# A change to a kernel

A Trainium2 kernel in raw Bass. Each change is traced through the code before it is run; then its result is given, and at the end why.

## The inputs

From the reference program:

~~~python
D_MODEL = 1024
BATCH = 1
SEQ = 256
DEPTH = 1
ATTN_HEADS = 8
ATTN_HD = 64
ATTN_WIDTH = ATTN_HEADS * ATTN_HD
DILATED_PATTERNS = ((128, 1), (512, 4), (2048, 16))
ATTN_BLOCK = 128
DN_HEADS = 4
DN_KD = 128
DN_VD = 128
DN_QK_WIDTH = DN_HEADS * DN_KD
DN_V_WIDTH = DN_HEADS * DN_VD
DN_CONV_DIM = 2 * DN_QK_WIDTH + DN_V_WIDTH
CONV_K = 4
DN_CHUNK = 64
D_MIX = ATTN_WIDTH + DN_V_WIDTH
IN_SPLITS = (ATTN_WIDTH, 2 * ATTN_WIDTH, 3 * ATTN_WIDTH,
             3 * ATTN_WIDTH + DN_CONV_DIM,
             3 * ATTN_WIDTH + DN_CONV_DIM + DN_V_WIDTH,
             3 * ATTN_WIDTH + DN_CONV_DIM + DN_V_WIDTH + DN_HEADS)
IN_COLS = 3 * ATTN_WIDTH + DN_CONV_DIM + DN_V_WIDTH + 2 * DN_HEADS
N_EXPERTS = 32
TOP_K = 4
D_EXPERT = 1024
SWIGLU_LIMIT = 7.0
SWIGLU_ALPHA = 1.702
MOE_BLOCK = 128
NORM_EPS = 1e-6
DEPTH_2 = 2
CHUNK = 64
Q_BLOCK = 128
A_HEADS = 8
A_HEAD_DIM = 64
A_WIDTH = A_HEADS * A_HEAD_DIM
IDX_HEADS = 8
IDX_DIM = 64
TOPK_MAX = 256
B_HEADS = 8
B_V = 64
def setup_inputs(seed=0):
    out = dict(first_inputs(seed))
    for name, value in second_inputs(seed + 1).items():
        if name != "x":
            out[name + "_2"] = value
    return out
def setup_inputs(seed=0):
    import zlib
    import numpy as np
    out = dict(_drawn_inputs(seed))
    spreads = {}
    factors = {'b_router': 3.273,
     'b1': 5.229,
     'b2': 7.308,
     'rel_bias_2': 3.538,
     'a_q_norm_2': 8.0,
     'a_k_norm_2': 8.0,
     'b_cq_norm_2': 8.0,
     'b_ckv_norm_2': 8.0,
     'b_q_norm_2': 8.0,
     'b_k_norm_2': 8.0,
     'b_gate_2': 8.0,
     'conv_b_2': 4.269}
    for name, (base, spread) in spreads.items():
        noise = np.random.default_rng([zlib.crc32(name.encode()), seed]).standard_normal(out[name].shape)
        drawn = base * np.exp(spread * noise) if base else spread * noise
        out[name] = __import__('jax').numpy.asarray(drawn.astype(out[name].dtype))
    for name, factor in factors.items():
        out[name] = (out[name] * factor).astype(out[name].dtype)
    return out
~~~

## The kernel

This version passes the check below. Parts that the changes do not touch are left out, as marked.

~~~python
from contextlib import ExitStack
import numpy as np
import concourse.bass as bass
from concourse import mybir
F32 = mybir.dt.float32
BF16 = mybir.dt.bfloat16
I32 = mybir.dt.int32
ALU = mybir.AluOpType
ACT = mybir.ActivationFunctionType
AX_X = mybir.AxisListType.X
P = 128
T = 256
TT = T // P
D = 1024
KT = D // P
# ... lines 16 to 18 left out
AH, AHD = 8, 64
AW = AH * AHD
# ... lines 21 to 27 left out
MAXB = T // SLOTS
NOV = T * TOPK // (SLOTS + 1)
# ... lines 30 to 32 left out
IDX_SCALE = float(8 ** -0.5 * IDH ** -0.5)
# ... lines 34 to 40 left out
REL = 2 * T
# ... lines 42 to 44 left out
class Plan:
    def __init__(self):
        self.bank, self.nth, self.at, self.used, self.n = [], [], {}, [0] * 8, 0
    def add(self, name, count):
        self.at[name] = len(self.bank)
# ... lines 50 to 52 left out
            self.bank.append(b)
            self.nth.append(self.used[b])
            self.used[b] += 1
    def __call__(self, name, i=0):
        g = self.at[name] + i
# ... lines 58 to 64 stand in the diff
        p.add(name, n)
    for lv in range(4):
        p.add(f"bx{lv}", 2)
# ... lines 68 to 74 stand in the diff
    p = Plan()
    for name, n in (("hT", 4), ("cv", 1), ("qi", 2), ("m1", 2), ("m2", 2), ("kiT", 1), ("ix0", 2), ("ix1", 4),
                    ("aq", 2), ("ak", 2), ("cqT", 2), ("ckvT", 1), ("av", 2), ("uq", 4), ("qaT", 2), ("kaT", 2),
                    ("ukv", 4), ("g0", 2), ("qbT", 4), ("kbT", 4), ("as0", 2), ("g1", 2), ("as1", 4), ("g2", 2),
                    ("at0", 2), ("ao0", 1), ("bs0", 2), ("g3", 2), ("at1", 4), ("ao1", 1), ("bs1", 4), ("bt0", 2),
# ... lines 80 to 83 left out
def constants():
    p = np.arange(P)[:, None]
    f = np.arange(P)[None, :]
    s = np.arange(T)[None, :]
# ... lines 88 to 98 left out
    for qt in range(TT):
# ... lines 100 to 107 left out
    ang = np.arange(T, dtype=np.float32)[:, None] * inv[None, :].astype(np.float32)
# ... lines 109 to 113 left out
    parts["ev"] = (be % NE)[:, None]
    parts["blk"] = np.arange(16)[None, :] + 0 * p
    parts["rep"] = (p % NE == np.arange(NE)[None, :])
    r = np.arange(REL) - (T - 1)
# ... lines 118 to 120 left out
    bucket = np.where(r > 0, 16, 0) + np.where(n < 8, n, large)
    parts["bucket"] = (np.arange(P)[:, None] == bucket[None, :])
    where, at, cols = {}, 0, []
# ... lines 124 to 129 left out
class Banks:
    def __init__(self, plan, banks, full, free, base=None, lap=None):
        self.plan, self.banks, self.f, self.e = plan, banks, full, free
# ... lines 133 to 139 left out
    def bank(self, name, i=0):
        return self.banks[self.plan(name, i)[0]]
    def room(self, name, i=0):
        b, n = self.count(name, i)
        return self.e[b], n
    def full(self, name, i=0):
        return self.f[self.plan(name, i)[0]]
    def ready(self, name, i=0):
        b, n = self.count(name, i)
        return self.f[b], n + 1
    def free(self, name, i=0):
        return self.e[self.plan(name, i)[0]]
    def taken(self, name, i=0):
        b, n = self.count(name, i)
        return self.e[b], n + 1
    def all_taken(self, *jobs, room=None):
# ... lines 156 to 160 left out
        if room is not None:
            b, at = self.plan(*room)
# ... lines 163 to 166 left out
FLAGS = [
# ... lines 168 to 174 left out
    "soft", "abx0", "abx", "gexp", "gb",
    "zx",
    "rr_in", "rr", "kqn",
    "dmat", "e_mat", "pq", "bmat",
    "vb", "oss", "ors", "dno",
    "top", "gate_e", "picked",
    "ov_hot",
    "rel_out", "rel_in",
    "b12_in", "norm_in",
    "acc_f",
    "st",
]
MFLAGS = [
    "sel", "x_f", "xe",
    "pgt_f", "pgt",
# ... lines 190 to 210 left out
def build_program(nc, A, consts, out):
# ... lines 212 to 215 left out
    with ctx:
# ... lines 217 to 225 left out
        hTbuf = sb("hTbuf", KT * T)
        hT = split(hTbuf[:], KT)
        biasbuf = sb("biasbuf", 8 * (P + T))
        normw = [sb(f"normw{i}", D) for i in range(2)]
        arena = sb("arena", 16800)
# ... lines 231 to 237 stand in the diff
        over_in = [sem(f"over_in{s}") for s in range(RING)]
        full = [sem(f"bank_full{b}") for b in range(8)]
        free = [sem(f"bank_free{b}") for b in range(8)]
        slot_in = [sem(f"slot_in{s}") for s in range(RING)]
        B = Banks(J, banks, full, free)
        def c(name, rows=P):
            at, n = CW[name]
            return con[0:rows, at:at + n]
# ... lines 246 to 252 left out
        def area(at, n):
            return arena[:, at:at + n]
# ... lines 255 to 261 left out
        ab = split(tiny(16), TT)
# ... lines 263 to 271 left out
        thin = tiny(16)
# ... lines 273 to 286 left out
        expo = [area(13312, 8 * P), hbuf[:, 0:8 * T]]
# ... lines 288 to 295 left out
        order = [("qk", 1, 0), ("qk", 3, 1), ("dq", 1, 3), ("dq", 3, 4), ("dq", 5, 5), ("v", 1, 2), ("z", 1, 6)]
        for nm, i, cc in order:
            load1(CH, A["w_in"][0, :, cc * CH:(cc + 1) * CH], (nm, i))
        load1(2 * DH, A["w_in"][0, :, 7 * CH:IN1], ("ab", 0))
# ... lines 300 to 304 left out
        ada_at = [[n for n, load in enumerate(loads1) if load[2] == (f"ag{g}", 0)][0] for g in range(3)]
        in_at, wo_at = ada_at[0] + 4, N1 - 2
# ... lines 307 to 312 left out
        def modulate(v, then, sh, nw, job, count):
            shift, scale = mod[:, 3 * sh * D:(3 * sh + 1) * D], mod[:, (3 * sh + 1) * D:(3 * sh + 2) * D]
            v.wait_ge(*B.taken(*job))
            then(v.scalar_tensor_tensor(out=scale, in0=scale, scalar=1.0, in1=normw[nw][:], op0=ALU.add, op1=ALU.mult))
            v.wait_ge(S["rs"], count)
            for tt in range(TT):
                then(v.scalar_tensor_tensor(out=h[:, tt, :], in0=x[:, tt, :], scalar=rs[:, tt:tt + 1], in1=scale,
# ... lines 320 to 324 left out
        def ada_t(pe, g):
            pe.wait_ge(*B.room(f"ag{g}"))
            rows, ws = B.bank(f"ag{g}"), []
            for i in range(4):
                w, landed = w1_slot(ada_at[g] + i)
# ... lines 330 to 336 left out
            for i in range(4):
                j = 4 * g + i
                ins = pe.matmul(rows[32 * i:32 * i + 32, :], ident[0:12, j:j + 1].to_broadcast([12, 32]), badr[0:12, :],
                                start=False, stop=True)
            ins.then_inc(B.full(f"ag{g}"), 1)
            for due in B.all_taken((f"ag{g}", 1), room=(f"ad{g}", 0)):
                pe.wait_ge(*due)
            for i in range(4):
                if i:
                    pe.wait_ge(*B.room(f"ad{g}", i))
                pe.matmul(B.bank(f"ad{g}", i)[:], ident[:, 32 * i:32 * i + 1].to_broadcast([P, P]), ada_rows, start=True,
                          stop=True).then_inc(B.full(f"ad{g}", i), 1)
        def ada_s(act, g):
            act.wait_ge(*B.ready(f"ag{g}"))
            act.activation(ada_rows, B.bank(f"ag{g}")[:], ACT.Copy).then_inc(B.free(f"ag{g}"), 1)
            for i in range(4):
                act.wait_ge(*B.ready(f"ad{g}", i))
                act.activation(mod[:, (4 * g + i) * CH:(4 * g + i + 1) * CH], B.bank(f"ad{g}", i)[:], ACT.Copy)\
                   .then_inc(B.free(f"ad{g}", i), 1)
        jobs1 = [("s0", "t0", "o0"), ("s1", "t1", "o1")]
        def soften_v(v, then, B, S, jobs, qt, scale, mask, buf, amax, bias=None):
            nk = P * (qt + 1)
            nh = CH // nk
            p4 = split(buf, 8)
            for j in range(8 // nh):
                v.wait_ge(*B.ready(jobs[0], j))
                hs = slice(j * nh, (j + 1) * nh)
                add = bias[:, hs, :] if bias is not None else mask.unsqueeze(1).to_broadcast([P, nh, nk])
# ... lines 365 to 368 left out
            if bias is not None:
                then(v.tensor_tensor(p4, p4, mask.unsqueeze(1).to_broadcast([P, 8, nk]), ALU.add))
            then(v.tensor_reduce(amax, p4, AX_X, ALU.max))
            v.tensor_scalar(amax, amax, -scale, None, ALU.mult).then_inc(S["attn_m"], 1)
        def count_v(v, then, S, qt, call, times, buf, den):
            nk = P * (qt + 1)
# ... lines 375 to 378 left out
        def result_v(v, then, B, S, jobs, call, dst, den, flag="attn_e"):
# ... lines 380 to 393 left out
        def turned_s(act, B, jobs, qt, PT):
            for j in range(2 * (qt + 1)):
                act.wait_ge(*B.ready(jobs[1], j))
                act.activation(PT[:, j * CH:(j + 1) * CH], B.bank(jobs[1], j)[:], ACT.Copy).then_inc(B.free(jobs[1], j), 1)
        def scores_t(pe, B, jobs, qt, ready, q, k):
            nk = P * (qt + 1)
# ... lines 400 to 402 left out
            for j in range(8 // nh):
                if j:
                    pe.wait_ge(*B.room(jobs[0], j))
# ... lines 406 to 408 left out
                ins.then_inc(B.full(jobs[0], j), 1)
        def values_t(pe, B, S, jobs, qt, call, val, buf, PT, flag="attn_e"):
            p4 = split(buf, 8)
            pe.wait_ge(S[flag], call + 1)
            for j in range(2 * (qt + 1)):
                pe.wait_ge(*B.room(jobs[1], j))
# ... lines 415 to 418 left out
                ins.then_inc(B.full(jobs[1], j), 1)
# ... lines 420 to 426 left out
            ins.then_inc(B.full(jobs[2]), 1)
# ... lines 428 to 431 left out
        def out_of_psum(act, name, n, dst):
            for j in range(n):
                act.wait_ge(*B.ready(name, j))
                act.activation(dst(j), B.bank(name, j)[:], ACT.Copy).then_inc(B.free(name, j), 1)
        def to_features(pe, B, name, src, kts=KT):
            for j in range((kts + 1) // 2):
                pe.wait_ge(*B.room(name, j))
# ... lines 439 to 442 left out
                ins.then_inc(B.full(name, j), 1)
        def feature_major(pe, B, name, j, w, first):
            pe.wait_ge(*B.room(name, j))
# ... lines 446 to 449 left out
            ins.then_inc(B.full(name, j), 1)
        def token_major(pe, B, name, j, xs, ws, kts, width=CH):
            pe.wait_ge(*B.room(name, j))
            for k in range(kts):
                ins = pe.matmul(B.bank(name, j)[:, 0:width], xs(k), ws(k), start=(k == 0), stop=(k == kts - 1))
            ins.then_inc(B.full(name, j), 1)
# ... lines 456 to 486 left out
        def delta_v(v, then):
            v.wait_ge(*B.taken("ab"))
# ... lines 489 to 506 left out
            v.tensor_tensor(Kt, Kt, qk_r[:, 8:16].unsqueeze(2).to_broadcast([P, 8, P]), ALU.mult).then_inc(S["kqn"], 1)
# ... lines 508 to 578 left out
            then(v.tensor_tensor(O, O, o_r.unsqueeze(2).to_broadcast([P, 8, P]), ALU.mult))
# ... lines 580 to 582 left out
        def delta_s(act):
            act.wait_ge(*B.taken("ab"))
            act.activation(beta, ab[:, :, 0:4], ACT.Exp, scale=-1.0)
            act.activation(nega, alog, ACT.Exp)
            act.wait_ge(S["soft"], 1)
            act.activation(sp_c, sp_b, ACT.Exp, scale=-1.0).then_inc(S["abx0"], 1)
            act.wait_ge(S["abx0"], 1)
            act.activation(sp_d, sp_c, ACT.Ln, bias=1.0).then_inc(S["abx"], 1)
            for j in range(6):
                act.wait_ge(*B.ready("tm", j))
                act.activation(tile4((Qt, Kt, Vt)[j // 2], j % 2), b4("tm", j), ACT.Copy).then_inc(B.free("tm", j), 1)
# ... lines 594 to 597 left out
            act.activation(Am, Am, ACT.Exp, scale=-1.0)
            act.activation(DTm, DTm, ACT.Exp).then_inc(S["dmat"], 1)
            ada_s(act, 2)
            for j in range(4):
                act.wait_ge(*B.ready("fm", j))
                act.activation(tile4((QTn, KTn)[j // 2], j % 2), b4("fm", j), ACT.Copy).then_inc(B.free("fm", j), 1)
            for nm, dst in (("aT", (AT,)), ("p2", (P2, P2T)), ("p4", (P4,))):
                for j in range(2 * len(dst)):
                    act.wait_ge(*B.ready(nm, j))
                    act.activation(tile4(dst[j // 2], j % 2), b4(nm, j), ACT.Copy).then_inc(B.free(nm, j), 1)
            for lv in range(4):
                for j in range(2):
                    act.wait_ge(*B.ready(f"bx{lv}", j))
                    act.activation(tile4(T1, j), b4(f"bx{lv}", j), ACT.Copy).then_inc(B.free(f"bx{lv}", j), 1)
            for nm, dst in (("u0", tile4(Vnew, 0)), ("u1", tile4(Vnew, 1)), ("wT", WT), ("st", St)):
                act.wait_ge(*B.ready(nm))
                act.activation(dst, b4(nm), ACT.Copy).then_inc(B.free(nm), 1)
        def delta_t(pe):
            def four(name, i, one, tt):
                pe.wait_ge(*B.room(name, i))
                for hd in range(4):
                    ins = one(b4(name, i)[:, hd, :], 4 * tt + hd)
                ins.then_inc(B.full(name, i), 1)
# ... lines 621 to 629 left out
            pe.wait_ge(*B.room("gc"))
# ... lines 631 to 633 left out
            pe.matmul(gb[:, 8:12], c("ones"), gdec[:, 0, :], start=True, stop=True).then_inc(B.full("gc"), 1)
            for tt in range(TT):
                four("row", tt, lambda out, u: pe.matmul(out, gdec[:, u // 4, u % 4:u % 4 + 1].to_broadcast([P, P]),
# ... lines 637 to 705 left out
        topn = route(2)
        flagc, posc = route(1)[0:NB3, :], route(1)[0:NB3, :]
        hot = route(16)[0:NB3, :]
        esel = route(48)[0:NE, :]
# ... lines 710 to 716 stand in the diff
        ysb = area(6 * CH, CH)
        psel = split(area(7 * CH, 2 * SLOTS), 2)
        pgate = split(area(7 * CH + 128, 2 * P), 2)
        pgt = [split(area(8 * CH + 256 * i, 2 * P), 2) for i in range(2)]
# ... lines 721 to 725 left out
        def moe_v(v, then):
# ... lines 727 to 741 left out
            v.tensor_tensor(lg, split(B.bank("rt")[:, 0:2 * NE], 2), brt.unsqueeze(1).to_broadcast([P, 2, NE]), ALU.add)\
# ... lines 743 to 748 left out
            v.tensor_scalar(topn.unsqueeze(2), top8[:, :, 0:1], -1.0, None, ALU.mult).then_inc(S["top"], 1)
# ... lines 750 to 753 left out
            v.tensor_copy(sel3.rearrange("p t (b e) -> p t b e", b=MAXB - 1),
                          sel.unsqueeze(2).to_broadcast([P, 2, MAXB - 1, NE])).then_inc(S["picked"], 1)
# ... lines 756 to 759 left out
            then(v.tensor_tensor(gatet[:, :, 0:NE], eg, gden.unsqueeze(2).to_broadcast([P, 2, NE]), ALU.mult))
# ... lines 761 to 768 left out
            for b in range(MAXB - 1):
                v.tensor_scalar(r3[:, :, b * NE:(b + 1) * NE], rankt[:, :, 0:NE], float(-SLOTS * (b + 1)), None, ALU.add)
# ... lines 771 to 775 left out
            v.wait_ge(*B.ready("ev"))
            v.tensor_copy(ovi[0:1, 0:15], B.bank("ev")[0:1, 0:15])
            v.tensor_copy(ovi[0:1, 15:16], B.bank("ev")[0:1, 32:33]).then_inc(B.free("ev"), 1)
            v.wait_ge(*B.ready("r3T"))
            v.tensor_copy(r3T[0:NB3], split(B.bank("r3T")[0:NB3, :], 4)).then_inc(B.free("r3T"), 1)
            v.wait_ge(*B.ready("ovc"))
            oc = B.bank("ovc")
            v.tensor_copy(rankt[:, :, NE:NBLK], split(oc[:, 0:32], 2)[:, :, 0:NOV])
            v.tensor_copy(gatet[:, :, NE:NBLK], split(oc[:, 32:64], 2)[:, :, 0:NOV])
# ... lines 785 to 792 stand in the diff
                v.tensor_scalar(psel[:, tt, :], c("slot")[:, 0:SLOTS], rankt[:, tt, bass.ds(i, 1)], None, ALU.is_equal)
                v.tensor_scalar(pgate[:, tt, :], c("slot"), rankt[:, tt, bass.ds(i, 1)], gatet[:, tt, bass.ds(i, 1)],
                                ALU.is_equal, ALU.mult)
            v.tensor_copy(bsel[par], esel[:, bass.ds(i, 1)].to_broadcast([NE, SLOTS])).then_inc(F["sel"], 1)
        def swiglu_v(v, F, n):
# ... lines 798 to 854 left out
        def moe_s(act):
            act.wait_ge(S["x_new"], 1)
            mean_squares(act, 1)
            out_of_psum(act, "h2T", 4, lambda j: hT[:, 2 * j:2 * j + 2, :].rearrange("p a b -> p (a b)"))
# ... lines 859 to 862 left out
            def xe_s(F, n):
                act.wait_ge(F["x_f"], n + 1)
                act.activation(xe, split(XB[:], KT), ACT.Copy).then_inc(F["xe"], 1)
            def exp_s(F, n):
                act.wait_ge(F["g_in"], n + 1)
                act.activation(eb, gb_, ACT.Exp, scale=-ALPHA).then_inc(F["g_exp"], 1)
            def out_s(F, n):
                act.wait_ge(F["at_f"], n + 1)
                act.activation(aT, YB[:].rearrange("p (q g s) -> p q g s", q=4, g=2), ACT.Copy).then_inc(F["aT"], 1)
                act.wait_ge(F["y_f"], n + 1)
                act.activation(ysb, YB[:], ACT.Copy).then_inc(F["ysb"], 1)
# ... lines 874 to 890 left out
        def moe_t(pe):
# ... lines 892 to 895 left out
            pe.wait_ge(*B.room("rt"))
            for tt in range(TT):
                for k in range(KT):
                    ins = pe.matmul(B.bank("rt")[:, tt * NE:(tt + 1) * NE], hT[:, k, tt * P:(tt + 1) * P], wrt[:, k, :],
                                    start=(k == 0), stop=(k == KT - 1))
            ins.then_inc(B.full("rt"), 1)
            pe.wait_ge(S["picked"], 1)
            pe.wait_ge(*B.room("rk"))
# ... lines 904 to 906 left out
            pe.matmul(bk[:, NE:2 * NE], c("ones"), sel[:, 0, :], start=False, stop=True).then_inc(B.full("rk"), 1)
            pe.wait_ge(*B.room("cnt"))
            for tt in range(TT):
                ins = pe.matmul(B.bank("cnt")[0:NB3, 0:1], sel3[:, tt, :], c("ones")[:, 0:1], start=(tt == 0), stop=(tt == 1))
            ins.then_inc(B.full("cnt"), 1)
            pe.wait_ge(*B.taken("cnt"))
            pe.wait_ge(*B.room("pos"))
            pe.matmul(B.bank("pos")[0:NB3, 0:1], c("before", NB3)[:, 0:NB3], flagc, start=True, stop=True)\
              .then_inc(B.full("pos"), 1)
            pe.wait_ge(S["ov_hot"], 1)
            pe.wait_ge(*B.room("ev"))
            pe.matmul(B.bank("ev")[0:1, 0:16], c("ev", NB3), hot, start=True, stop=True)
            pe.matmul(B.bank("ev")[0:1, 32:33], flagc, c("ones", NB3)[:, 0:1], start=True, stop=True)\
              .then_inc(B.full("ev"), 1)
            pe.wait_ge(*B.room("r3T"))
            for i, m in enumerate((r3, g3)):
                for tt in range(TT):
                    ins = pe.transpose(B.bank("r3T")[0:NB3, (2 * i + tt) * P:(2 * i + tt + 1) * P], m[:, tt, :], ident)
            ins.then_inc(B.full("r3T"), 1)
            pe.wait_ge(*B.taken("r3T"))
            pe.wait_ge(*B.room("ovc"))
# ... lines 928 to 936 stand in the diff
                pe.matmul(ACC[b][:], zeros[:, 0:P], zeros[:, P:P + CH], start=True, stop=False, skip_group_check=True)
            def weights(i, ch):
                s = (N1 + ch) % RING
                return slot(s).rearrange("p (k n) -> p k n", k=4), (slot_in[s], 16 * (per_slot[s] + 1) + 16 * i)
# ... lines 941 to 1040 left out
        def expert_chunk(e, ch):
            rows = slice((ch % 2) * CH, (ch % 2 + 1) * CH)
            if ch < 4:
                src = A["w1"][0, e, rows, (ch // 2) * D:(ch // 2 + 1) * D]
            else:
                src = A["w2"][0, e, rows, :]
            return src.rearrange("(k p) n -> p k n", p=P)
        def later_sync(sp):
            sp.wait_ge(S["x_new"], 1)
# ... lines 1050 to 1064 stand in the diff
                s = (N1 + ch) % RING
                return s, slot(s).rearrange("p (k n) -> p k n", k=4)
            with sp.Fori(1, NE) as e:
                for ch in range(RING):
                    s, dst = views(ch)
                    sp.wait_ge(M[readers[ch]], e)
                    sp.dma_start(dst, expert_chunk(e, ch)).then_inc(slot_in[s], 16)
            sp.wait_ge(*B.taken("ev"))
            nov = sp.value_load(ovi[0:1, 15:16], min_val=0, max_val=NOV)
            with sp.Fori(0, NOV) as j:
                with sp.If(j < nov):
                    e = sp.value_load(ovi[0:1, bass.ds(j, 1)], min_val=0, max_val=NE - 1)
# ... lines 1077 to 1090 left out
        score = [area(12800, P), area(12928, T)]
        swork = [area(13184, P), area(13312, T)]
        selm = [area(13568, P), area(13696, T)]
        kiT = area(13952, T)
# ... lines 1095 to 1107 left out
        cqT, ckvT = split(area(7 * D, 3 * T), 3), split(area(11776, 2 * T), 2)
# ... lines 1109 to 1116 left out
        expo2 = [area(8 * D, 8 * P), hbuf[:, 0:8 * T]]
        PT2 = extra(4 * D, 8 * T)
        mtmp = [area(7 * D + CH * i, CH) for i in range(2)]
        mT = split(extra(0, 2 * D), KT)
        actT = split(extra(0, FT * T), FT)
        yval, ygat, fe = ([area(CH * (3 * i + k), CH) for i in range(2)] for k in range(3))
        bias_t = [split(biasbuf[:, 0:8 * P], 8), split(biasbuf[:, 8 * P:8 * P + 8 * T], 8)]
# ... lines 1124 to 1161 left out
        def layer_banks(l):
            return Banks(JL, banks, full, free, J.used, l)
        jobs2 = {nm: [(f"{nm}s{qt}", f"{nm}t{qt}", f"{nm}o{qt}") for qt in range(TT)] for nm in "ab"}
        NPAR = 11
        def layer_params(sp, l):
            cr = A["conv_w_2"][l].rearrange("j (a n) -> (j a) n", n=P)
            for dst, src in ((normw[1][:], A["norm_mix_2"][l].partition_broadcast(P)),
# ... lines 1169 to 1171 left out
                             (w_cq, A["b_cq_norm_2"][l].partition_broadcast(P)),
                             (w_ckv, A["b_ckv_norm_2"][l].partition_broadcast(P)),
                             (w_aq, A["a_q_norm_2"][l].partition_broadcast(P)),
                             (w_ak, A["a_k_norm_2"][l].partition_broadcast(P)),
                             (w_bq, A["b_q_norm_2"][l].partition_broadcast(P)),
                             (w_bk, A["b_k_norm_2"][l].partition_broadcast(P)),
                             (gate_rows[0:4, :], A["b_gate_2"][l].rearrange("(a n) -> a n", n=CH))):
                sp.dma_start(dst, src).then_inc(L["in"], 16)
        def layers_sync(sp):
            sp.wait_ge(S["acc_f"], 1)
            layer_params(sp, 0)
            with sp.Fori(0, LAYERS) as l:
                BL = layer_banks(l)
                for n, (kts, width, srcs, reader) in enumerate(loads2):
# ... lines 1186 to 1193 left out
                    else:
                        bank = JL(name, i)[0]
                        sp.wait_ge(full[bank], BL.value(bank, 0))
                    w = width // len(srcs)
                    for i, src in reversed(list(enumerate(srcs))):
                        sp.dma_start(view[:, :, i * w:(i + 1) * w], src(l).rearrange("(k p) n -> p k n", p=P))\
                          .then_inc(landed, 16)
                    if n == RING2 - 1:
                        sp.wait_ge(L["x_new"], 2 * l + 1)
                        sp.dma_start(normw[0][:], A["norm_ffn_2"][l].partition_broadcast(P)).then_inc(L["in_ffn"], 16)
# ... lines 1204 to 1235 left out
        def layers_v(v):
            with v.Fori(0, LAYERS) as l:
# ... lines 1238 to 1247 left out
                for qt in range(TT):
                    nk = P * (qt + 1)
# ... lines 1250 to 1285 left out
                for r in range(SELK // 8):
                    src = score if r == 0 else swork
# ... lines 1288 to 1299 left out
                for at, m, w in ((0, q16, w_aq), (16, k16, w_ak)):
                    then(v.tensor_tensor(m, m, st_r[:, at:at + 16].unsqueeze(2).to_broadcast([P, 16, 64]), ALU.mult))
                    v.tensor_tensor(m, m, w.unsqueeze(1).to_broadcast([P, 16, 64]), ALU.mult).then_inc(L["an_q"], 1)
# ... lines 1303 to 1336 left out
                for at, m, w in ((0, q16, w_bq), (16, k16, w_bk)):
                    then(v.tensor_tensor(m, m, bst_r[:, at:at + 16].unsqueeze(2).to_broadcast([P, 16, BQK]), ALU.mult))
                    v.tensor_tensor(m, m, w.unsqueeze(1).to_broadcast([P, 16, BQK]), ALU.mult).then_inc(L["bn"], 1)
# ... lines 1340 to 1351 left out
                v.wait_ge(S["rel_in"], 16 * 2 * TT)
# ... lines 1353 to 1419 left out
        def layers_s(act):
            with act.Fori(0, LAYERS) as l:
# ... lines 1422 to 1427 left out
                def copy(name, n, dst, width=CH, f=ACT.Copy, scale=1.0):
                    for j in range(n):
                        act.wait_ge(*BL.ready(name, j))
                        act.activation(dst(j), BL.bank(name, j)[:, 0:width], f, scale=scale).then_inc(BL.free(name, j), 1)
# ... lines 1432 to 1437 left out
                for j in range(2):
# ... lines 1439 to 1442 left out
                    act.activation(m1[:, j, :], pb[:, 0:M1], ACT.Copy).then_inc(BL.free("m1", j), 1)
# ... lines 1444 to 1455 left out
                def turned(name, dst, kts):
                    for j in range((kts + 1) // 2):
                        k = min(2, kts - 2 * j)
                        act.wait_ge(*BL.ready(name, j))
                        act.activation(dst[:, 2 * j:2 * j + k, :].rearrange("p a b -> p (a b)"), BL.bank(name, j)[:, 0:k * T],
                                       ACT.Copy).then_inc(BL.free(name, j), 1)
# ... lines 1462 to 1479 left out
                for j in range(4):
# ... lines 1481 to 1485 left out
                    act.activation(kb[:, tt, half * 384:(half + 1) * 384].rearrange("p (h e) -> p h e", h=4)[:, :, 0:64],
                                   pb[:, :, 0:64], ACT.Copy).then_inc(BL.free("ukv", j), 1)
                gates_s(0)
                for name, dst in (("qbT", qbT), ("kbT", kbT)):
                    for j in range(4):
                        act.wait_ge(*BL.ready(name, j))
                        act.activation(dst[0:BQK, 2 * j:2 * j + 2, :].rearrange("p a b -> p (a b)"),
                                       BL.bank(name, j)[0:BQK, :], ACT.Copy).then_inc(BL.free(name, j), 1)
# ... lines 1494 to 1509 left out
                for i in range(UPC):
                    for part, y in enumerate((yval[i % 2], ygat[i % 2])):
# ... lines 1512 to 1515 left out
                        for k in range(2):
                            m = part * FT + 2 * i + k
                            ins = act.activation(split(y, 2)[:, k, :], pb[:, k, :], ACT.Identity,
                                                 scale=conv_cols[:, 88 + m:89 + m], bias=conv_cols[:, 132 + m:133 + m])
                        ins.then_inc(L["yconv"], 1)
                    act.wait_ge(*BL.taken("up", 2 * i + 1))
                    act.activation(fe[i % 2], ygat[i % 2], ACT.Exp, scale=-1.0).then_inc(L["fexp"], 1)
        def layers_t(pe):
            with pe.Fori(0, LAYERS) as l:
# ... lines 1525 to 1545 left out
                pe.wait_ge(*BL.room("cv"))
                for i in range(2):
                    ins = pe.transpose(BL.bank("cv")[:, 88 * i:88 * i + 88], conv_rows[i][0:88, :], ident[0:88, 0:88])
                ins.then_inc(BL.full("cv"), 1)
                wait_taken("hT", 4)
# ... lines 1551 to 1556 left out
                pe.wait_ge(*BL.room("kiT"))
                for tt in range(TT):
                    ins = pe.transpose(BL.bank("kiT")[:, tt * P:(tt + 1) * P], kidup[:, tt, :], ident)
                ins.then_inc(BL.full("kiT"), 1)
                wait_taken("kiT", 1)
                wait_taken("qi", 2)
                for qt in range(TT):
                    nk = P * (qt + 1)
                    nh = CH // nk
                    for j in range(8 // nh):
                        pe.wait_ge(*BL.room(f"ix{qt}", j))
                        for i in range(nh):
                            hd = head(j * nh + i)
                            lo = 64 * (hd % 2)
                            ins = pe.matmul(BL.bank(f"ix{qt}", j)[:, i * nk:(i + 1) * nk],
                                            qiT[lo:lo + 64, hd // 2, qt * P:(qt + 1) * P], kiT[lo:lo + 64, 0:nk],
                                            start=True, stop=True)
                        ins.then_inc(BL.full(f"ix{qt}", j), 1)
                def gates_t(i):
                    w = weights()
                    for tt in range(TT):
                        pe.wait_ge(*BL.room(f"g{i}", tt))
                        for k in range(KT):
                            pe.matmul(BL.bank(f"g{i}", tt)[:], hT[:, k, tt * P:(tt + 1) * P], w[:, k, :], start=(k == 0),
                                      stop=False)
                        pe.matmul(BL.bank(f"g{i}", tt)[:], ident[0:4, i:i + 1].to_broadcast([4, P]), gate_rows[0:4, :],
                                  start=False, stop=True).then_inc(BL.full(f"g{i}", tt), 1)
                def scores(n):
                    qt, nk = n % 2, P * (n % 2 + 1)
                    if n < 2:
                        scores_t(pe, BL, jobs2["a"][qt], qt, [("qaT", 2), ("kaT", 2), ("av", 2)],
                                 lambda hd: qaT[64 * (hd % 2):64 * (hd % 2) + 64, hd // 2, qt * P:(qt + 1) * P],
                                 lambda hd: kaT[64 * (hd % 2):64 * (hd % 2) + 64, hd // 2, 0:nk])
                    else:
                        scores_t(pe, BL, jobs2["b"][qt], qt, [("qbT", 4), ("kbT", 4), ("ukv", 4)],
                                 lambda hd: qbT[0:BQK, hd, qt * P:(qt + 1) * P], lambda hd: kbT[0:BQK, hd, 0:nk])
                def values(n):
                    val = va if n < 2 else vb
                    values_t(pe, BL, L, jobs2["ab"[n // 2]][n % 2], n % 2, 4 * l + n,
# ... lines 1596 to 1603 left out
                tokens("uq", weights(), 3, src=cqT, widths=(CH, 256))
# ... lines 1605 to 1608 left out
                tokens("ukv", weights(), 2, src=ckvT, widths=(CH, CH))
                gates_t(0)
                pe.wait_ge(L["bn"], 2 * l + 2)
                for name, src in (("qbT", qb), ("kbT", kb)):
                    for j in range(4):
                        pe.wait_ge(*BL.room(name, j))
                        for i in range(4):
                            hd, tt = 2 * j + i // 2, i % 2
                            ins = pe.transpose(BL.bank(name, j)[0:BQK, i * P:(i + 1) * P], src[:, tt, hd * BQK:(hd + 1) * BQK],
                                               ident)
                        ins.then_inc(BL.full(name, j), 1)
# ... lines 1620 to 1632 left out
                tokens("pa", weights(), 4, src=yaT, widths=(CH, CH))
# ... lines 1634 to 1637 left out
                tokens("pb", weights(), 4, src=ybT, widths=(CH, CH))
# ... lines 1639 to 1641 left out
                for half in range(2):
                    tokens("wo", weights(), KT, src=mT, at=2 * half)
# ... lines 1644 to 1650 left out
                for j in range(4):
                    pe.wait_ge(*BL.room("dn", j))
                for i in range(DNC):
                    w = weights()
                    for k in range(4 * i, min(4 * i + 4, FT)):
                        if k % 2 == 0:
                            pe.wait_ge(L["act"], UPC * l + k // 2 + 1)
                        for j in range(4):
# ... lines 1659 to 1661 left out
                            if k == FT - 1:
                                ins.then_inc(BL.full("dn", j), 1)
# ... lines 1664 to 1668 left out
        def _(sp):
            sp.dma_start(c_col, A["c"][0].rearrange("(k p) -> p k", p=P), allow_slow_non_contiguous=True).then_inc(S["first_in"], 16)
            sp.dma_start(badr[0:12, :], A["b_ada"][0].rearrange("(a n) -> a n", n=CH)).then_inc(S["first_in"], 16)
            for n, (dst, src, _) in enumerate(loads1):
                if n == 4:
                    for dst2, src2 in ((con[:], consts), (x[:, :, :], A["x"][0].rearrange("(t p) n -> p t n", p=P)),
                                       (normw[0][:], A["norm1_w"][0].partition_broadcast(P))):
                        sp.dma_start(dst2, src2).then_inc(S["x_in"], 16)
                if n == RING:
                    for dst2, src2 in ((normw[1][:], A["norm2_w"][0].partition_broadcast(P)),
                                       (convrow[0:48, :], A["conv_w"][0].rearrange("j (a n) -> (j a) n", n=P)),
                                       (alog, A["A_log"][0].partition_broadcast(P)),
                                       (dtb, A["dt_bias"][0].partition_broadcast(P)),
                                       (dnw, A["dn_norm_w"][0].partition_broadcast(P)),
                                       (wrt, A["w_router"][0].rearrange("(k p) n -> p k n", p=P)),
# ... lines 1684 to 1689 stand in the diff
            for ch in range(RING):
                n = N1 + ch
                sp.wait_ge(*B.ready(*loads1[n - RING][2]))
                sp.dma_start(slot(n % RING).rearrange("p (k n) -> p k n", k=4), expert_chunk(0, ch))\
                  .then_inc(slot_in[n % RING], 16)
            later_sync(sp)
        @block.gpsimd
# ... lines 1697 to 1713 left out
        def _(v):
# ... lines 1715 to 1723 left out
            v.tensor_copy(silu_c, cs_d.unsqueeze(2).to_broadcast([P, KT, 32])).then_inc(S["cs"], 1)
            v.wait_ge(S["ss"], 1)
            v.tensor_scalar(ms, ss, 1.0 / D, EPS, ALU.mult, ALU.add).then_inc(S["ms"], 1)
            modulate(v, then, 0, 0, ("ad0", 3), 1)
# ... lines 1728 to 1733 left out
            for j in range(6):
                v.wait_ge(S["conv_y"], j + 1)
                pb = bview(B.bank("dq", j), 2)
                for back in range(1, CONV_K):
                    tap = CONV_K - 1 - back
                    for i in range(2):
                        m = 2 * j + i
                        ins = v.scalar_tensor_tensor(out=dT[:, m, back:], in0=pb[:, i, 0:T - back],
# ... lines 1742 to 1745 left out
                ins.then_inc(B.free("dq", j), 1)
                if j in (2, 4):
                    silu_v(j // 2 - 1)
            for qt in range(TT):
                soften_v(v, then, B, S, jobs1[qt], qt, AHD ** -0.5, c(f"dilneg{qt}"), expo[qt], amax[qt])
# ... lines 1751 to 1764 left out
        def _(act):
            act.wait_ge(S["first_in"], 2 * 16)
            act.activation(cs_e, c_col, ACT.Exp, scale=-1.0).then_inc(S["cexp"], 1)
            act.wait_ge(S["x_in"], 3 * 16)
            mean_squares(act, 0)
            ada_s(act, 0)
            out_of_psum(act, "hT", 4, lambda j: hT[:, 2 * j:2 * j + 2, :].rearrange("p a b -> p (a b)"))
# ... lines 1772 to 1777 stand in the diff
                if i:
                    act.wait_ge(S["dq_s"], i)
                act.activation(silu_e, dT[:, 4 * i:4 * i + 4, :].rearrange("p a b -> p (a b)"), ACT.Exp, scale=-1.0)\
                   .then_inc(S["dexp"], 1)
            for j in range(6):
                act.wait_ge(*B.ready("dq", j))
                for i in range(2):
                    m = 2 * j + i
                    ins = act.activation(dT[:, m, :], bview(B.bank("dq", j), 2)[:, i, :], ACT.Copy,
                                         scale=conv_c[:, 36 + m:37 + m])
# ... lines 1788 to 1792 left out
            act.wait_ge(*B.ready("ab"))
            act.activation(ab, split(B.bank("ab")[:, 0:16], 2), ACT.Copy).then_inc(B.free("ab"), 1)
            for due in B.all_taken(("z", 2)):
                act.wait_ge(*due)
            act.activation(normw[0][:], area(D, D), ACT.Exp, scale=-1.0).then_inc(S["zx"], 1)
            for qt in range(TT):
                exps_s(act, S, qt, qt, AHD ** -0.5, expo[qt], amax[qt], den[qt])
# ... lines 1800 to 1804 left out
            out_of_psum(act, "catA", 2, lambda j: hT[:, 2 * j:2 * j + 2, :].rearrange("p a b -> p (a b)"))
            out_of_psum(act, "catD", 2, lambda j: hT[:, 4 + 2 * j:6 + 2 * j, :].rearrange("p a b -> p (a b)"))
            moe_s(act)
        @block.tensor
        def _(pe):
            pe.wait_ge(S["first_in"], 2 * 16)
            pe.wait_ge(S["cs"], 1)
            ada_t(pe, 0)
            pe.wait_ge(S["h_new"], 2)
            to_features(pe, B, "hT", lambda k, tt: h[:, tt, k * P:(k + 1) * P])
# ... lines 1815 to 1820 stand in the diff
            for nm, per in (("qk", 2), ("qk", 2), ("dq", 2), ("dq", 2), ("dq", 2)):
                w, landed = w1_slot(n)
                pe.wait_ge(*landed)
                for i in range(per):
# ... lines 1825 to 1827 left out
            for nm in ("v", "z"):
                w, landed = w1_slot(n)
                pe.wait_ge(*landed)
                for tt in range(TT):
                    token_major(pe, B, nm, tt, lambda k: hT[:, k, tt * P:(tt + 1) * P], lambda k: split(w, KT)[:, k, :], KT)
# ... lines 1833 to 1836 left out
            pe.wait_ge(*B.room("ab"))
            for tt in range(TT):
                for k in range(KT):
                    ins = pe.matmul(B.bank("ab")[:, 8 * tt:8 * tt + 8], hT[:, k, tt * P:(tt + 1) * P], wab[:, k, :],
                                    start=(k == 0), stop=(k == KT - 1))
            ins.then_inc(B.full("ab"), 1)
            n += 1
            for qt in range(TT):
                scores_t(pe, B, jobs1[qt], qt, [("qk", 4), ("v", 2)],
# ... lines 1846 to 1852 left out
            def project(first, last):
                for half in range(2):
                    w, landed = w1_slot(wo_at + half)
                    pe.wait_ge(*landed)
                    for tt in range(TT):
                        j = 2 * half + tt
                        if first == 0:
                            pe.wait_ge(*B.room("wo", j))
                        for k in range(first, last):
                            ins = pe.matmul(B.bank("wo", j)[:], hT[:, k, tt * P:(tt + 1) * P], split(w, KT)[:, k, :],
                                            start=(k == 0), stop=(k == KT - 1))
                        if last == KT:
                            ins.then_inc(B.full("wo", j), 1)
# ... lines 1866 to 1918 left out
def kernel(**inputs):
# ... lines 1920 to 1923 left out
    for name in INPUTS:
        arrays[f"in_{name}_dram"] = np.ascontiguousarray(inputs[name])
        aps[name] = nc.dram_tensor(f"in_{name}_dram", inputs[name].shape, F32, kind="ExternalInput").ap()
    table, _ = constants()
    arrays["in_shape_constants_dram"] = table
    consts = nc.dram_tensor("in_shape_constants_dram", table.shape, F32, kind="ExternalInput").ap()
    out = nc.dram_tensor("out_0_dram", (1, T, D), F32, kind="ExternalOutput").ap()
# ... lines 1931 to 1933 left out
~~~

## The check

Each version is built for the chip and then run in the instruction-level simulator with its race detector on. The run must end, and the outputs must be finite and agree with the reference within bounds. A version can fail by a data race, a semaphore race, a deadlock, NaN or inf, wrong values, a read of memory that it has not written, or a refusal by the build. The simulator fills memory that was never written with NaN and refuses most reads of bytes that still belong to an earlier tile.

## Change 1, to the kernel above

~~~diff
--- before.py
+++ after.py
@@ -58,7 +58,7 @@
         return self.bank[g], self.nth[g]
 def first_plan():
     p = Plan()
-    for name, n in (("ag0", 1), ("ad0", 4), ("hT", 4), ("convT", 1), ("qk", 4), ("dq", 6), ("v", 2), ("z", 2), ("ab", 1),
+    for name, n in (("ag0", 1), ("ad0", 4), ("hT", 4), ("convT", 1), ("rel", 1), ("qk", 4), ("dq", 6), ("v", 2), ("z", 2), ("ab", 1),
                     ("s0", 2), ("s1", 4), ("ag1", 1), ("ad1", 4), ("t0", 2), ("o0", 1), ("t1", 4), ("o1", 1),
                     ("tm", 6), ("gc", 1), ("row", 2), ("ag2", 1), ("ad2", 4), ("fm", 4), ("kk", 2), ("kq", 2), ("aT", 2),
                     ("p2", 4), ("p4", 2), ("zz", 4), ("xx", 4)):
@@ -68,7 +68,7 @@
         p.add(f"xl{lv}", 4 if lv < 3 else 2)
     for name, n in (("u0", 1), ("u1", 1), ("wT", 1), ("st", 1), ("ws", 1), ("qs", 1), ("od", 2),
                     ("catA", 2), ("wo", 4), ("catD", 2), ("h2T", 4), ("rt", 1), ("rk", 1), ("cnt", 1), ("pos", 1),
-                    ("ev", 1), ("r3T", 1), ("ovc", 1), ("rel", 1)):
+                    ("ev", 1), ("r3T", 1), ("ovc", 1)):
         p.add(name, n)
     return p
 def layer_plan():
@@ -231,7 +231,7 @@
         small = sb("small", 736)
         ovi = sb("ovi", 16, I32)
         banks = [ctx.enter_context(nc.psum_tensor(f"bank{b}", [P, CH], F32)) for b in range(8)]
-        scratch = nc.dram_tensor("bias_rows", (P, 8, REL), F32, kind="Internal").ap()
+        scratch = nc.dram_tensor("bias_rows", (8, REL), F32, kind="Internal").ap()
         S = {n: sem("s_" + n) for n in FLAGS}
         M = {n: sem("moe_" + n) for n in MFLAGS}
         L = {n: sem("layer_" + n) for n in LFLAGS}
@@ -710,7 +710,7 @@
         b12 = area(7 * D, 3 * D)[0:NE, :]
         sel3, r3, g3 = (split(area(10 * D + 200 * i, 2 * NB3), 2) for i in range(3))
         r3T = split(area(11 * D, 4 * P), 4)
-        relrow = area(11 * D + 512, REL)[0:8, :]
+        relrow = area(12 * D + 512, REL)[0:8, :]
         xe = split(area(0, CH), KT)
         gb_, ub, eb, act_b = (area(CH * (1 + i), CH) for i in range(4))
         aT = area(5 * CH, CH).rearrange("p (q g s) -> p q g s", q=4, g=2)
@@ -785,8 +785,6 @@
             v.tensor_copy(esel[:, 0:NE], ident[0:NE, 0:NE])
             v.tensor_copy(esel[:, NE:NBLK], oc[0:NE, 64:64 + NOV]).then_inc(B.free("ovc"), 1)
             v.wait_ge(*B.taken("ovc"))
-            v.wait_ge(*B.ready("rel"))
-            v.tensor_scalar(relrow, B.bank("rel")[0:8, :], float(AHD ** 0.5), None, ALU.mult).then_inc(B.free("rel"), 1)
             experts_v(v, then)
         def pick_v(v, F, n, i, par):
             for tt in range(TT):
@@ -928,9 +926,6 @@
             for i in range(4):
                 pe.matmul(B.bank("ovc")[:, 16 * i:16 * i + 16], r3T[0:NB3, i, :], hot, start=True, stop=True)
             pe.matmul(B.bank("ovc")[0:NE, 64:80], c("rep", NB3), hot, start=True, stop=True).then_inc(B.full("ovc"), 1)
-            pe.wait_ge(*B.room("rel"))
-            pe.matmul(B.bank("rel")[0:8, :], thin[0:32, 0:8], c("bucket", 32), start=True, stop=True)\
-              .then_inc(B.full("rel"), 1)
             wait_all(pe)
             pe.wait_ge(S["init"], 2)
             for b in range(4):
@@ -1050,15 +1045,12 @@
             sp.dma_start(b12[:, 0:2 * D], A["b1"][0]).then_inc(S["b12_in"], 16)
             sp.dma_start(b12[:, 2 * D:3 * D], A["b2"][0]).then_inc(S["b12_in"], 16)
             sp.dma_start(normw[0][:], A["final_norm_w"].partition_broadcast(P)).then_inc(S["norm_in"], 16)
-            sp.wait_ge(*B.taken("rel"))
-            sp.dma_start(scratch.rearrange("p h n -> h p n"), relrow.unsqueeze(1).to_broadcast([8, P, REL]))\
-              .then_inc(S["rel_out"], 16)
             sp.wait_ge(S["rel_out"], 16)
             for qt in range(TT):
                 nk = P * (qt + 1)
                 for odd in range(2):
                     at = qt * 8 * P + odd * 4 * nk
-                    src = bass.AP(scratch.tensor, odd * REL + T - 1 - P * qt, [[8 * REL - 1, P], [2 * REL, 4], [1, nk]])
+                    src = bass.AP(scratch.tensor, odd * REL + T - 1 - P * qt, [[-1, P], [2 * REL, 4], [1, nk]])
                     sp.dma_start(split(biasbuf[:, at:at + 4 * nk], 4), src).then_inc(S["rel_in"], 16)
             readers = ["gate_f", "gate_f", "up_f", "up_f", "y_f", "y_f"]
             def views(ch):
@@ -1684,6 +1676,9 @@
                                        (brt, A["b_router"][0].partition_broadcast(P)),
                                        (thin[0:32, 0:8], A["rel_bias_2"])):
                         sp.dma_start(dst2, src2).then_inc(S["small_in"], 16)
+                if n == ada_at[1]:
+                    sp.wait_ge(*B.taken("rel"))
+                    sp.dma_start(scratch, relrow).then_inc(S["rel_out"], 16)
                 if n >= RING:
                     sp.wait_ge(*B.ready(*loads1[n - RING][2]))
                 sp.dma_start(dst, src.rearrange("(k p) n -> p k n", p=P)).then_inc(slot_in[n % RING], 16)
@@ -1772,6 +1767,8 @@
             act.wait_ge(*B.ready("convT"))
             act.activation(conv_c, B.bank("convT")[:, 0:48], ACT.Copy).then_inc(B.free("convT"), 1)
             act.wait_ge(*B.taken("convT"))
+            act.wait_ge(*B.ready("rel"))
+            act.activation(relrow, B.bank("rel")[0:8, :], ACT.Copy, scale=float(AHD ** 0.5)).then_inc(B.free("rel"), 1)
             out_of_psum(act, "qk", 4, lambda j: qkT[:, 2 * j:2 * j + 2, :].rearrange("p a b -> p (a b)"))
             def silu_s(i):
                 act.wait_ge(*B.taken("dq", 2 * i + 1))
@@ -1815,6 +1812,9 @@
             pe.wait_ge(S["small_in"], 8 * 16)
             pe.wait_ge(*B.room("convT"))
             pe.transpose(B.bank("convT")[:, 0:48], convrow[0:48, :], ident[0:48, 0:48]).then_inc(B.full("convT"), 1)
+            pe.wait_ge(*B.room("rel"))
+            pe.matmul(B.bank("rel")[0:8, :], thin[0:32, 0:8], c("bucket", 32), start=True, stop=True)\
+              .then_inc(B.full("rel"), 1)
             for j in range(4):
                 pe.wait_ge(*B.taken("hT", j))
             n = in_at
~~~

### Trace

1. Hunks in order.
 - `first_plan`: job "rel" moves from last to the place after "convT". Every later first-plan job gets another index and possibly another bank.
 - `scratch`: shape (P, 8, REL) becomes (8, REL), that is 8 x 512 in DRAM.
 - `relrow`: arena columns 11776..12287 become 12800..13311, rows 0..7.
 - `moe_v`: the ready wait and scaled evacuation of "rel" go.
 - `moe_t`: the "rel" matmul goes.
 - `later_sync`: the taken wait and the replicated DMA go; the source partition step of the bias load becomes -1.
 - SP load loop: at `n == ada_at[1]`, a wait on "rel" taken and a DMA `scratch <- relrow`, with `rel_out` +16.
 - ACT: evacuation of "rel" with scale 8 after "convT".
 - PE: the "rel" matmul after the "convT" transpose.

2. Bank order. The plan lists ag0, ad0 x4, hT x4, convT, rel, qk. PE issues ada_t(0), hT, convT, rel, then the qk chunks. Program order and plan order agree at the insertion. The job count before the move and after it is the same. The lines of `add` that choose a bank are left out. If they take banks in rotation, convT is job 9 on bank 1, rel is job 10 on bank 2, and qk starts at job 11 on bank 3. Jobs behind rel then all shift by one and keep their distances, and the total `J.used` at the end is the same, so the layer base does not move. The group catA 2, wo 4, catD 2 still spans eight consecutive jobs, so wo may stay open while catD passes. No count is broken in what is printed.

3. Does the new bank have one owner at a time? PE waits `B.room("rel")`, writes, and increments full on the matmul. ACT waits `B.ready("rel")`, reads, and increments free on the activation. The next user of the bank waits its own room. The Trainium skill makes an engine-attached increment fire on completion, so PE and ACT do not meet in that bank. This closes.

4. Operand bytes. The lhsT is `thin[0:32, 0:8]`, loaded among the small loads with `small_in`. PE executes `pe.wait_ge(S["small_in"], 8 * 16)` just before convT, and thin is the last pair printed in that list. `c("bucket", 32)` lies in `con`, loaded under `x_in`. PE has already passed `h_new >= 2`, whose producer depends on x, and the convT transpose beside it reads `ident`, used for the hT transposes before. Output [8, 512] fp32 is exactly 2 KiB, one bank. K is 32 on both sides. Legal.

5. ACT evacuation. Input is PSUM rows 0..7, output SBUF rows 0..7, both 512 columns fp32. `ACT.Copy` with `scale=` is the form used in the dq evacuation. The value 64 ** 0.5 = 8 is the former factor. All 8 x 512 elements are written, so the DMA reads no unwritten SBUF.

6. Can SP's new wait close a cycle? Loads run ag0 as the first group; `in_at = ada_at[0] + 4`. Seven w_in chunks and ab are printed in the neighbourhood; with ada_at[0] = 0 and ag1 after ab, ada_at[1] would be 12. The list around it is partly left out. Six readers for `range(RING)` give RING = 6. Small loads are issued at n = 6. PE reaches rel after loads 0..3, con and x at n = 4, and the small loads at n = 6. ACT reaches it after hT and convT. None of these needs load 12. At n = 10, load 4's reader must have consumed its slot, which already puts PE past rel. At n = 12 SP's new wait is only for the ACT copy. The circle does not exist if ada_at[1] lies behind RING, and the PE sequence (qk, dq, v, z, ab, scores, later ag1) fits that.

7. Semaphore meaning. `B.taken("rel")` is free[b] >= n + 1. Earlier increments of the bank come from earlier jobs, serialised by room. The wait passes only after ACT's copy is complete. `rel_out` receives one DMA of 16 in all, and `sp.wait_ge(S["rel_out"], 16)` needs the full count, which the Trainium skill gives as the landed condition. So the write of scratch is ordered before the four reads. Closed.

8. Indices of the new source. Offset is odd * 512 + 255 - 128 * qt, minus p, plus 1024 * h, plus k.
 - qt 0, odd 0: p = 0 starts at 255; p = 127 starts at 128; last k = 127 gives 382.
 - qt 1, odd 0: p = 0 starts at 127; p = 127 starts at 0; last k = 255 at p = 0 gives 382.
 - odd 1, h = 3: row 7, offset 3584 + 382 = 3966 < 4096.
 Minimum 0, so every element is in bounds. The old form used p * (4096 - 1): copy p, shifted by -p. All copies were equal, so the values match.

9. Is a partition step of -1 on a DRAM source accepted? Dim 0 only steps through DRAM here; the SBUF side stays with one row per partition. The Trainium skill lets a DMA source repeat elements, so overlapping windows are fine. It does not state a sign rule for a DRAM step. The old skewed replication avoided a negative step, so a refusal remains possible.

10. `relrow` lifetime. The written region is 12800..13311. `expo[0]` starts at 13312, the very next column. r3T ends at 11776. The final layer's `score` at 12800 and `swork` at 13184 come after `rel_in`-era work: layers follow `acc_f`, which is late, and SP passes `rel_out` before the expert loop feeding it. That pair is ordered through SP's weight loads.

11. What of the first layer's tiles? After ACT writes relrow, ACT copies qk and dq, and later the delta tiles (Qt, Kt, Vt, T1, St). Only SP waits on `rel_out`, in `later_sync`. If an attention tile covers columns 12800..13311, its writer could race the DMA read. The lines that place qkT, dT, PT, ada_rows and the delta tiles are left out. Printed placements, area(D, D), expo at 13312 and the routing areas, do not touch the range. This remains open, with no overlap shown.

12. Removed waits. SP used to reach the biasbuf loads after routing finished on VectorE; now it needs only `x_new` and `rel_out`. Does something use biasbuf between `x_new` and the end of routing? The printed users of biasbuf are `bias_t` in the layers, behind `rel_in >= 64`. `esel` lives through the experts, so the route areas cannot lie in biasbuf under the old order. No printed reader in that window. `moe_v` keeps its `taken("ovc")` wait and PE keeps `wait_all` before the expert accumulators, so nothing else hung on rel.

13. Weighing. Matmul, copy, counts, bounds and SP's wait all close. The riskiest new access is the DMA read of relrow at 12800..13311; its start is closed by `sp.wait_ge(*B.taken("rel"))`, while its end rests on the range staying untouched by unseen tiles. Behind it comes the negative DRAM step. No printed line shows a fault, so a pass is the likelier forecast, with a data race as the main alternative.

Verdict before the run: it passes the check (chance of passing: 64 in 100).

### Result

The version was refused by the build.

~~~text
ValueError: I-122: neuron-cc cannot compile the DMA traced at kernel.py:1054. Its source access pattern on bias_rows is [[-1, 128], [1024, 4], [1, 128]] ([step, count] in elements, after Bass reshaped it to match the other side), starting at element 255. Dim 0 has a step of -1, and only a later dim may step backwards through DRAM. Issue one DMA for each step of dim 0, or copy in forward order and reorder afterwards (a matmul with a flipped identity reverses the partitions of finite values).
  line 1932, in kernel: r = run_bass_kernel_spmd(nc, [arrays], core_ids=[0])
~~~

## Trying a fix

Step 9 foresaw this refusal. The message's [-1, 128] is the changed `src` line, and element 255 is its start for qt 0, odd 0. Forward partition steps need shifted copies: 128 rows sets in `scratch`, stride 4096, step 4095. The early matmul, evacuation and store stay.

~~~diff
--- before.py
+++ after.py
@@ -232,5 +232,5 @@
         ovi = sb("ovi", 16, I32)
         banks = [ctx.enter_context(nc.psum_tensor(f"bank{b}", [P, CH], F32)) for b in range(8)]
-        scratch = nc.dram_tensor("bias_rows", (8, REL), F32, kind="Internal").ap()
+        scratch = nc.dram_tensor("bias_rows", (P, 8, REL), F32, kind="Internal").ap()
         S = {n: sem("s_" + n) for n in FLAGS}
         M = {n: sem("moe_" + n) for n in MFLAGS}
@@ -1051,5 +1051,5 @@
                 for odd in range(2):
                     at = qt * 8 * P + odd * 4 * nk
-                    src = bass.AP(scratch.tensor, odd * REL + T - 1 - P * qt, [[-1, P], [2 * REL, 4], [1, nk]])
+                    src = bass.AP(scratch.tensor, odd * REL + T - 1 - P * qt, [[8 * REL - 1, P], [2 * REL, 4], [1, nk]])
                     sp.dma_start(split(biasbuf[:, at:at + 4 * nk], 4), src).then_inc(S["rel_in"], 16)
             readers = ["gate_f", "gate_f", "up_f", "up_f", "y_f", "y_f"]
@@ -1679,5 +1679,6 @@
                 if n == ada_at[1]:
                     sp.wait_ge(*B.taken("rel"))
-                    sp.dma_start(scratch, relrow).then_inc(S["rel_out"], 16)
+                    sp.dma_start(scratch.rearrange("p h n -> h p n"), relrow.unsqueeze(1).to_broadcast([8, P, REL]))\
+                      .then_inc(S["rel_out"], 16)
                 if n >= RING:
                     sp.wait_ge(*B.ready(*loads1[n - RING][2]))
~~~

Dim 0 now steps forward by 4095, and copy p shifted back by p holds the same values as before. The store and load forms are those of the passing kernel, and one increment of 16 still matches the wait on `rel_out`. The remaining risk is older than the patch: an unseen arena tile over columns 12800 to 13311 may be written while the store still reads `relrow`. No printed line shows such an overlap, so a pass is likelier. Chance of passing: 77 in 100.

The patched version passed the check.

The run confirms that the build accepts the 4095 step and that no further fault shows in the check; the patched version was not run on a chip. The patch cures the fault and keeps the early job, but gives up the single row set. "Forward partition steps need shifted copies" is too strong: the message itself offers one DMA for each step, or a forward copy reordered afterwards.

## Why change 1 failed

The rule comes from the build's message: a DRAM source may step backwards in a later dim, but not in dim 0. The elements read were in bounds and were the intended ones; only the form of the pattern is refused.

Before the change the copies protected this load. Copy p lies p * `8 * REL` elements into `scratch`, so the skew of -p still left a forward step.

On a chip. The build refuses this version, so no program exists and nothing reaches a chip.

The trace in hindsight. Step 9 reached the place and left it open. It noted that "The old skewed replication avoided a negative step, so a refusal remains possible", and set nothing further against it. Step 13 then ranked it behind a race in step 11 for which no overlap was shown, and declared "No printed line shows a fault". That sentence is false: the printed `[-1, P]` is the step that the build refuses.

The printed code gave the evidence. The old kernel wrote 128 identical copies of 8 x 512 fp32, 2 MiB of DRAM, and in the printed load they serve to turn -1 into `8 * REL - 1`. Such a cost calls for a reason, and the changed line removes what it bought. Knowledge of the builder's rule on dim 0 then settles the case, since `[-1, P]` is printed in the diff.

Step 8's bounds (0 to 3966, below 4096) are right, but they show values only, not that the pattern can be compiled. The overlap that step 11 left open did not show in the run of the patched version, which still reads `relrow` from the same columns at the same place.

To carry over. When a change gives a DMA a hand-built source pattern in DRAM, check the sign of dim 0's step as well as the bounds: the build refuses a DRAM source whose dim 0 steps backwards.
